# A change to a kernel

A Trainium2 kernel in Tile for eight cores. Each change is traced through the code before it is run; then its result is given, and at the end why.

## The inputs

From the reference program:

~~~python
D_MODEL = 1024
BATCH = 1
SEQ = 1024
DEPTH = 2
N_MEM = 256
D_MAIN = D_MODEL
N_POOL_GROUPS = 4
POOL_WINDOWS = (2, 4, 8, 16)
POOL_GROUP = D_MAIN // N_POOL_GROUPS
FOX_HEADS = 16
FOX_HEAD_DIM = D_MAIN // FOX_HEADS
MEM_HEADS = 4
MEM_HEAD_DIM = 128
D_MEM = MEM_HEADS * MEM_HEAD_DIM
D_MIX = D_MAIN + D_MEM
D_IN = 2 * D_MIX
N_A = DEPTH // 2
N_B = DEPTH - N_A
Q_BLOCK = 128
ALPHA = (2 * DEPTH) ** 0.25
BETA = (8 * DEPTH) ** -0.25
LN_EPS = 1e-5
kernel_name = "yoco_pool_fox_memory_deepnorm"
_drawn_inputs = setup_float32
def setup_float32(seed: int = 0) -> dict:
    key = jax.random.key(0)
    ks = jax.random.split(key, 12)
    x = jax.random.normal(ks[0], (BATCH, SEQ, D_MODEL), jnp.float32)
    mem = jax.random.normal(ks[1], (BATCH, N_MEM, D_MODEL), jnp.float32)
    w_in = jax.random.normal(ks[2], (DEPTH, D_MODEL, D_IN), jnp.float32) * D_MODEL ** -0.5
    w_mem_kv = jax.random.normal(ks[3], (DEPTH, D_MODEL, 2 * D_MEM), jnp.float32) * D_MODEL ** -0.5
    w_out = jax.random.normal(ks[4], (DEPTH, D_MIX, D_MODEL), jnp.float32) * (D_MIX ** -0.5 * BETA)
    ln_g = 1.0 + 0.02 * jax.random.normal(ks[5], (DEPTH, D_MODEL), jnp.float32)
    ln_b = 0.02 * jax.random.normal(ks[6], (DEPTH, D_MODEL), jnp.float32)
    pool_w = jax.random.normal(ks[7], (N_A, N_POOL_GROUPS, POOL_GROUP, POOL_GROUP), jnp.float32) * POOL_GROUP ** -0.5
    pool_scale = 1.0 + 0.1 * jax.random.normal(ks[8], (N_A, D_MAIN), jnp.float32)
    w_kv_shared = jax.random.normal(ks[9], (D_MODEL, 2 * D_MAIN + FOX_HEADS), jnp.float32) * D_MODEL ** -0.5
    b_forget = jax.random.uniform(ks[10], (FOX_HEADS,), jnp.float32, 1.0, 5.0)
    return {"x": x, "mem": mem, "w_in": w_in, "w_mem_kv": w_mem_kv, "w_out": w_out,
            "ln_g": ln_g, "ln_b": ln_b, "pool_w": pool_w, "pool_scale": pool_scale,
            "w_kv_shared": w_kv_shared, "b_forget": b_forget}
def setup_float32(seed=0):
    import zlib
    import numpy as np
    out = dict(_drawn_inputs(seed))
    spreads = {}
    factors = {'mem': 3.305,
     'w_mem_kv': 3.125,
     'pool_scale': 4.015,
     'b_forget': 22.04,
     'w_kv_shared': 3.273}
    for name, (base, spread) in spreads.items():
        noise = np.random.default_rng([zlib.crc32(name.encode()), seed]).standard_normal(out[name].shape)
        drawn = base * np.exp(spread * noise) if base else spread * noise
        out[name] = __import__('jax').numpy.asarray(drawn.astype(out[name].dtype))
    for name, factor in factors.items():
        out[name] = (out[name] * factor).astype(out[name].dtype)
    return out
def setup_inputs():
    return {k: jnp.asarray(v).astype(jnp.bfloat16) for k, v in setup_float32(0).items()}
~~~

## The kernel

This version passes the check below. Parts that the changes do not touch are left out, as marked.

~~~python
import ml_dtypes
import numpy as np
import concourse.bass as bass
from concourse import mybir
bf = mybir.dt.bfloat16
f32 = mybir.dt.float32
f32r = mybir.dt.float32r
ALU = mybir.AluOpType
ACT = mybir.ActivationFunctionType
AX = mybir.AxisListType
D = 1024
ALPHA = 4.0 ** 0.25
EPS = 1e-5
NEG = -1e30
MEM_SCALE = 128.0 ** -0.5
# ... lines 16 to 33 left out
def _pair_table():
    p = np.arange(128)[:, None]
    q = np.arange(128)[None, :]
    same, other = (p == q).astype(np.float32), (np.abs(p - q) == 64).astype(np.float32)
    t = np.concatenate([0.5 * (same + other), 0.5 * (same - other)], axis=1)
    return t.astype(ml_dtypes.bfloat16)
def kernel(tc, ins, outs):
    nc = tc.nc
    bands_d = nc.inline_tensor(_band_table(), name="bands")
    pair_d = nc.inline_tensor(_pair_table(), name="pairs")
    with (
        tc.sbuf_pool(name="const", bufs=1) as P,
        tc.sbuf_pool(name="work", bufs=2) as W,
        tc.sbuf_pool(name="pt", bufs=16) as PT,
        tc.psum_pool(name="psa", bufs=4) as PA,
        tc.psum_pool(name="psb", bufs=2) as PB,
        tc.manual_schedule(),
    ):
        _body(tc, nc, ins, outs, bands_d, pair_d, P, W, PT, PA, PB)
class Plan:
# ... lines 54 to 111 stand in the diff
    rmem1 = P.tile([128, 2, 4, 64], bf, name="rmem1")
    og = [[P.tile([128, 8, 256], bf, name=f"og{a}{i}") for i in range(2)] for a in range(2)]
    def wcols(src, off, n):
        return src[:, bass.ds(off, n)].rearrange("(c p) n -> p c n", p=128)
    def load(eng, name, src, off, n, tag=None):
        t = P.tile([128, 8, n], bf, name=name, tag=tag or name)
        eng.dma_start(out=t[:], in_=wcols(src, off, n))
# ... lines 119 to 126 left out
    w_mk, w_mv, w_qm, w_gm = [None] * 2, [None] * 2, [None] * 2, [None] * 2
    w_u = load(ACTE, "w_u", w_in[0], g * 256, 256)
    xT = P.tile([128, 8, 512], bf, name="xT")
# ... lines 130 to 133 left out
    w_qm[0] = load(SP, "w_qm0", w_in[0], 1024 + g * 128, 128)
    xh = P.tile([16, 1024], bf, name="xh")
    POOL.dma_start(out=xh[:], in_=x[0, bass.ds(r * 496, 16), :])
    band = P.tile([128, 288], bf, name="band")
    POOL.dma_start(out=band[:], in_=bands_d[bass.ds(pid, 1), :, :].rearrange("o p n -> (o p) n"))
# ... lines 139 to 144 left out
    w_gm[0] = load(SP, "w_gm0", w_in[0], 2560 + g * 128, 128)
    w_mv[0] = load(SP, "w_mv0", w_mkv[0], 512 + g * 128, 128)
    ones = P.tile([128, 128], f32, name="ones")
# ... lines 148 to 158 left out
    ident = P.tile([128, 128], bf, name="ident")
    POOL.tensor_copy(ident[:], identf[:])
    vecs = P.tile([32, 128], bf, name="vecs")
    POOL.memset(vecs[:], 0.0)
    POOL.dma_start(out=vecs[0:8, :], in_=ins["ln_g"][0].rearrange("(c p) -> c p", p=128))
    POOL.dma_start(out=vecs[8:16, :], in_=ins["ln_b"][0].rearrange("(c p) -> c p", p=128))
    POOL.dma_start(
        out=vecs[16:18, :], in_=ins["pool_scale"][0, bass.ds(g * 256, 256)].rearrange("(c p) -> c p", p=128)
# ... lines 167 to 172 stand in the diff
    a_hi = float(ml_dtypes.bfloat16(ALPHA))
    a_lo = float(ml_dtypes.bfloat16(ALPHA - a_hi))
    POOL.tensor_scalar(a_id[:, 0, :], identf[:], a_hi, None, ALU.mult)
    POOL.tensor_scalar(a_id[:, 1, :], identf[:], a_lo, None, ALU.mult)
    def load_wout(l, groups):
        t = P.tile([128, 12, 1024], bf, name=f"w_out{l}")
        src = w_out[l].rearrange("(c p) n -> p c n", p=128)
        for eng, a, b in groups:
            eng.dma_start(out=t[:, a:b, :], in_=src[:, a:b, :])
# ... lines 182 to 192 stand in the diff
            s = cc.sems[sems[key]]
            inc = cc.remote_dma_broadcast_einops(out, in_, remote_sem=s, **kw)
            return lambda: cc.wait_inc(s, inc, acquire=[out])
        v_aug = P.tile([128, 8, 2, 65], bf, name="v_aug")
        POOL.memset(v_aug[:, :, :, 64:65], 2.0)
# ... lines 198 to 201 left out
        for t in range(4):
            DVE.memset(q_aug[t][64:128, :, :], 0.0)
            DVE.memset(q_aug[t][64:68, :, :], 1.0)
# ... lines 205 to 212 stand in the diff
            return PA.tile([128, 512], dt, name=name, tag="a")
        def warm(n):
            ps = pa("ps_warm")
            for _ in range(n):
                PE.matmul(ps[:], lhsT=zeros[:, 0:128], rhs=zeros[:], start=True, stop=True)
        def pb(name):
            return PB.tile([128, 1024], f32, name=name, tag="b")
        def gate_tanh(ps):
            t = W.tile([128, 512], bf, name="gate_t", tag="gate_t")
            ACTE.activation(t[:], ps, ACT.Tanh, scale=0.5)
            return t
        def gate_mul(t, ps, name, tag):
            o = P.tile([128, 512], bf, name=name, tag=tag)
            DVE.scalar_tensor_tensor(o[:], t[:], 1.0, ps, ALU.add, ALU.mult)
            return o
        def mem_k(l):
            mkT = P.tile([128, 256], f32r, name=f"mkT{l}", tag="mkT")
            ps = pa("ps_mk")
# ... lines 231 to 234 left out
        def mem_v(l):
            mv = P.tile([128, 2, 128], bf, name=f"mv{l}", tag="mv")
# ... lines 237 to 245 left out
        def mem_q(l, rhs):
# ... lines 247 to 249 left out
            qT = P.tile([128, 512], f32r, name=f"qmT{l}", tag="qmT")
# ... lines 251 to 257 left out
        def mem_scores(qT, mkT, halves=(0, 1)):
            out = []
            for i in halves:
                S = pb("ps_ms")
                nm = W.tile([128, 2], f32, name="nm", tag="nm")
                sm = W.tile([128, 2], f32, name="sm", tag="sm")
                p = W.tile([128, 2, 256], bf, name="pm", tag="pm")
                for b in range(2):
                    o = (2 * i + b) * 128
                    PE.matmul(S[:, b * 256 : b * 256 + 256], lhsT=qT[:, o : o + 128], rhs=mkT[:], start=True, stop=True)
                DVE.tensor_reduce(
                    nm[:], S[:, 0:512].rearrange("p (b n) -> p b n", b=2), axis=AX.X, op=ALU.max, negate=True
                )
                POOL.tensor_scalar(nm[:], nm[:], MEM_SCALE, None, ALU.mult)
                for b in range(2):
                    ACTE.activation(
                        p[:, b, :], S[:, b * 256 : b * 256 + 256], ACT.Exp, bias=nm[:, b : b + 1],
                        scale=MEM_SCALE, accum_out=sm[:, b : b + 1],
                    )
                out.append((p, sm))
            return out
# ... lines 279 to 301 left out
        ps = pa("ps_zh")
# ... lines 303 to 319 left out
        qT = mem_q(0, xcol0)
        pmT = P.tile([128, 2, 512], bf, name="pmT")
        for j in range(2):
            ps = pa("ps_pm")
            js = slice(j * 128, (j + 1) * 128)
            for b in range(4):
# ... lines 326 to 331 left out
                if b == 0:
                    for c in range(8):
                        PE.matmul(
                            head, lhsT=w_u[:, c, js], rhs=zh[:, c, :], start=False, stop=(c == 7),
                            skip_group_check=True,
                        )
                else:
                    PE.matmul(
                        head, lhsT=u[:, b - 1, js], rhs=band[:, 256:272], start=False, stop=True,
                        skip_group_check=True,
                    )
            (DVE.tensor_copy if j else ACTE.copy)(pmT[:, j, :], ps[:])
        ps = pa("ps_vec", bf)
        PE.transpose(ps[:, 0:32], vecs[:], ident[0:32, 0:32])
        vecT = P.tile([128, 32], f32, name="vecT")
        DVE.tensor_copy(vecT[:, 0:16], ps[:, 0:16])
# ... lines 348 to 373 stand in the diff
        POOL.dma_start(out=wo0[:, 8:12, :], in_=src[:, 8:12, :])
        gate = mem_gate(0, xcol0)
        mem_norm(p)
        mv = mem_v(0)
        zps = [pb(f"ps_z{n}") for n in range(2)]
# ... lines 379 to 387 stand in the diff
        POOL.dma_start(out=w_vf[:, :, 0:128], in_=wcols(kv, 1024 + pid * 128, 128))
        with nc.allow_non_contiguous_dma(reason="two forget columns"):
            POOL.dma_start(out=w_vf[:, :, 128:130], in_=wcols(kv, 2048 + pid * 2, 2))
        w_k = load(POOL, "w_k", kv, pid * 128, 128)
        bfg_b = P.tile([128, 2], bf, name="bfg_b")
# ... lines 393 to 407 stand in the diff
            for i in range(4):
                out0(8 + i, n, from_half(rmem0, i, slice(None)))
            DVE.bn_stats(st[:, n, :], zps[n][:, 0:512])
        warm(9)
        mvr = W.tile([128, 2], f32, name="mvar0", tag="mvar")
        DVE.bn_aggr(mvr[:], st[:].rearrange("p a b -> p (a b)"))
        rs = W.tile([128, 1], f32, name="rs0", tag="rs")
# ... lines 415 to 446 stand in the diff
        def held_load(name, src, off, tag=None):
            t = P.tile([128, 8, 128], bf, name=name, tag=tag or name)
            POOL.tensor_copy(t[0:1, 0, 0:1], xg[0][0:1, 0, 0, 0:1])
            SP.dma_start(out=t[:], in_=wcols(src, off, 128))
            return t
        w_q = held_load("w_q", w_in[1], pid * 128)
        w_g1 = held_load("w_g1", w_in[1], 1536 + pid * 128)
        w_qm[1] = held_load("w_qm1", w_in[1], 1024 + g * 128, tag="w_qm0")
        w_mk[1] = held_load("w_mk1", w_mkv[1], g * 128, tag="w_mk0")
        w_gm[1] = held_load("w_gm1", w_in[1], 2560 + g * 128, tag="w_gm0")
        w_mv[1] = held_load("w_mv1", w_mkv[1], 512 + g * 128, tag="w_mv0")
        pairf = P.tile([128, 2, 128], f32, name="pairf")
# ... lines 459 to 468 left out
        def xrhs(a, c):
            return xg[c // 2][:, 4 * a : 4 * a + 4, c % 2, :]
# ... lines 471 to 506 left out
        pair = P.tile([128, 2, 128], bf, name="pair")
        lnB = P.tile([128, 2, 512], bf, name="lnB")
        wo1 = P.tile([128, 12, 1024], bf, name="w_out1", tag="w_out0")
        xmem = lambda c: xg[c // 2][:, bass.ds(r * 4, 4), c % 2, :]
        T = {}
        hold = lambda: dict(id=-1, eng="PE", end=0.0, readers=[])
        hk, hv = [hold(), hold()], [hold(), hold()]
        plan = Plan({"a": [None, None, hk[0], hk[1]], "b": hv})
        add = plan.add
# ... lines 516 to 544 left out
        def e_rows():
# ... lines 546 to 552 left out
            src = w_out[1].rearrange("(c p) n -> p c n", p=128)
# ... lines 554 to 562 left out
        f1 = add("ACT", 1.55, e_ln, [f0])
        f3 = add("DVE", 0.3, e_lf, [f1])
        f4 = add("PE", 0.35, e_pc, [f3], takes="a")
        f5 = add("DVE", 0.9, e_c3, reads=[f4])
        rows = add("SP", 3.4, e_rows, [f5])
        pair_in = add("NET", 2.5, lambda: None, [rows])
        wo1_in = add("NET", 9.0, lambda: None, [pair_in])
# ... lines 570 to 596 stand in the diff
                        (ACTE.copy if t else DVE.tensor_copy)(
# ... lines 598 to 620 stand in the diff
                PE.matmul(ps[:, 0:256], lhsT=w_mk[1][:, c, :], rhs=memT[:, c, :], start=(c == 0), stop=(c == 7))
        def e_mv():
            T["mv"] = ps = pa("ps_mv")
            for j in range(2):
                for c in range(8):
                    PE.matmul(
# ... lines 627 to 637 stand in the diff
        for i in range(2):
            d = {}
            def e_s(i=i, d=d):
                d["S"] = pb("ps_ms")
# ... lines 642 to 646 left out
            def e_x(d=d):
# ... lines 648 to 651 left out
            def e_n(d=d):
                POOL.tensor_scalar(d["nm"][:], d["nm"][:], MEM_SCALE, None, ALU.mult)
            def e_e(i=i, d=d):
                d["sm"] = W.tile([128, 2], f32, name="sm", tag="sm")
                d["p"] = T["p"][i] = W.tile([128, 2, 256], bf, name="pm", tag="pm")
                for b in range(2):
                    ACTE.activation(
                        d["p"][:, b, :], d["S"][:, b * 256 : b * 256 + 256], ACT.Exp, bias=d["nm"][:, b : b + 1],
                        scale=MEM_SCALE, accum_out=d["sm"][:, b : b + 1],
# ... lines 661 to 675 stand in the diff
            for j in range(2):
                for b in range(4):
                    PE.transpose(
                        T["mt"][j][:, b * 128 : (b + 1) * 128], T["p"][b // 2][:, b % 2, j * 128 : (j + 1) * 128], ident[:]
                    )
        def e_my():
            T["my"] = ps = pa("ps_my")
            for j in range(2):
                PE.matmul(ps[:], lhsT=mv[:, j, :], rhs=pmT[:, j, :], start=(j == 0), stop=(j == 1))
        def e_sendmem():
# ... lines 686 to 702 stand in the diff
            qt, i = b // 2, b % 2
            for h in range(2):
                d = {}
                def e_s(b=b, qt=qt, i=i, h=h, d=d):
                    n = (b + 1) * 128
                    S = d["S"] = pb("ps_s")
                    lq = q_aug[qt][:, h, i * 128 : (i + 1) * 128]
                    for o in range(0, b * 128, 512):
                        e = min(o + 512, b * 128)
                        PE.matmul(S[:, o:e], lhsT=lq, rhs=k_aug[:, h, o:e], start=True, stop=True)
                    PE.matmul(S[:, n - 128 : n], lhsT=lq, rhs=k_aug[:, h, n - 128 : n], start=True, stop=False)
                    PE.matmul(S[:, n - 128 : n], lhsT=ident[:], rhs=mask_s[:], start=False, stop=True)
                def e_x(b=b, qt=qt, i=i, h=h, d=d):
# ... lines 716 to 723 stand in the diff
        for qt in range(4):
            def e_m(qt=qt):
                pm = T["pm", qt] = pa("ps_m")
                for h in range(2):
                    for i in range(2):
                        o = h * 256 + i * 128
                        PE.matmul(
                            pm[64:65, o : o + 128], lhsT=negm[qt][:, h, i : i + 1], rhs=ident[:], start=True, stop=True
# ... lines 732 to 739 stand in the diff
                def e_st(qt=qt, kb=kb, lo=lo):
                    st = T["st", qt, kb] = PA.tile([128, 2, 256], f32, name="ps_st", tag="a")
                    for h in range(2):
                        PE.matmul(
                            st[:, h, lo:256], lhsT=k_aug[:, h, kb * 128 : (kb + 1) * 128],
                            rhs=q_aug[qt][:, h, lo:256], start=True, stop=True,
                        )
                def e_ex(qt=qt, kb=kb, lo=lo):
                    pt = pts[qt, kb] = PT.tile([128, 2, 256], bf, name="pt")
                    ACTE.activation(pt[:, :, lo:256], T["st", qt, kb][:, :, lo:256], ACT.Exp, scale=0.125)
                def e_af(qt=qt, kb=kb, lo=lo):
                    pt = pts[qt, kb]
                    POOL.affine_select(
# ... lines 753 to 762 stand in the diff
                def e_pv(b=b, qt=qt, kbs=kbs):
                    o = T["o", b] = pa("ps_o")
                    i = b % 2
                    for h in range(2):
                        for kb in kbs:
                            PE.matmul(
                                o[:, h * 65 : h * 65 + 65], lhsT=pts[qt, kb][:, h, i * 128 : (i + 1) * 128],
                                rhs=v_aug[:, kb, h, :], start=(kb == kbs[0]), stop=(kb == kbs[-1]),
                            )
                def e_y(b=b):
                    o3 = T["o", b][:, 0:130].rearrange("p (h d) -> p h d", h=2)
                    rc = W.tile([128, 2], f32, name="rc", tag="rc")
                    DVE.reciprocal(rc[:], o3[:, :, 64])
                    yb = T["yb", b] = W.tile([128, 2, 64], bf, name="yb", tag="yb")
                    DVE.tensor_tensor(yb[:], o3[:, :, 0:64], rc[:].unsqueeze(2).to_broadcast([128, 2, 64]), ALU.mult)
                def e_t(b=b):
                    T["yt", b] = pa("ps_yt", bf)
                    PE.transpose(T["yt", b][:, 0:128], T["yb", b][:].rearrange("p h d -> p (h d)"), ident[:])
                def e_o(b=b):
                    bs = slice((b % 4) * 128, (b % 4 + 1) * 128)
                    DVE.tensor_tensor(
# ... lines 784 to 793 stand in the diff
            for n in range(2):
                PE.matmul(
                    zt1[a][64 * n : 64 * n + 64, 0:512], lhsT=lhsT, rhs=wo1[:, i, n * 512 : (n + 1) * 512],
                    start=False, stop=(i == 7), skip_group_check=True,
                )
        def e_send(a):
            got_main1[a] = exchange(f"main1{a}", rmain1[a][:], smain1[a][:], rearrange="R p S f -> S p R f")
# ... lines 801 to 806 stand in the diff
                    PE.matmul(
                        zt[o, (c % 4) * 128 : (c % 4 + 1) * 128], lhsT=x1o[:, a, c, :],
                        rhs=ident[:], start=False, stop=False, skip_group_check=True,
                    )
            else:
                for i in range(4):
                    z_mm(a, rmem1[:, a, i, :], 8 + i)
        def e_main(a, i0):
            for i in range(i0, i0 + 4):
# ... lines 816 to 827 stand in the diff
            st = W.tile([128, 6], f32, name="st1", tag="st1")
            DVE.bn_stats(st[:], zt[:, 0:512])
            mvr = ln[a] = W.tile([128, 2], f32, name="mvar1", tag="mvar")
# ... lines 831 to 863 stand in the diff
                o = n * 512 + i * 256
                SP.dma_start(
# ... lines 866 to 881 stand in the diff
        e_main(1, 4)
# ... lines 883 to 890 stand in the diff
~~~

## The check

Each version is built for the chip and then run in the instruction-level simulator with its race detector on. The run must end, and the outputs must be finite and agree with the reference within bounds. A version can fail by a data race, a semaphore race, a deadlock, NaN or inf, wrong values, a read of memory that it has not written, or a refusal by the build. The simulator fills memory that was never written with NaN and refuses most reads of bytes that still belong to an earlier tile. Tile gives a tile its slot at its first write; tiles of one tag take their slots in the order in which the code first writes them, while other ready work may be reordered; a deadlock over slots is found when the kernel is built. The race detector takes semaphore waits and drains, with what follows from them, as order. Queue order serves between TensorE's matmuls and transposes, except in the row-tile case below; on another engine it does not order a compute instruction's write after an earlier compute instruction's read, whatever the distance. It also counts as data races, when nothing orders them, two engines on one PSUM bank and 32-partition quadrant, reads included; two matmuls from different row tiles of one tiling mode into one bank and quadrant; and two Pool instructions in which different Q7 cores both read or both write the same 16 partitions, the cores being counted from each operand's start partition. A wait on an engine's compute instruction covers its earlier compute instructions. Most reads of SBUF or PSUM bytes last written under another tensor's name are refused, padding included.

## Change 1, to the kernel above

~~~diff
--- before.py
+++ after.py
@@ -54,58 +54,94 @@
     HOP = 0.15
     def __init__(self, rings):
         self.tasks = []
-        self.rings = {k: list(v) for k, v in rings.items()}
-    def add(self, eng, dur, emit, deps=(), rank=0.0, takes=(), reads=()):
+        self.rings = rings
+    def add(self, eng, dur, emit, deps=(), tail=0.0, takes=(), reads=()):
         t = dict(
             id=len(self.tasks), eng=eng, dur=dur, emit=emit, deps=[d for d in deps if d is not None],
-            rank=rank, takes=list(takes), readers=[], end=None,
+            tail=tail, takes=list(takes), readers=[], end=None,
         )
         for r in reads:
             r["readers"].append(t)
             t["deps"].append(r)
         self.tasks.append(t)
         return t
-    def run(self):
-        free, order, left = {}, [], list(self.tasks)
-        while left:
+    def gap(self, d, t):
+        return self.HOP if d["eng"] != t["eng"] else 0.0 if t["eng"] == "PE" else 0.06
+    def levels(self):
+        level = {}
+        for t in reversed(self.tasks):
+            level[t["id"]] = level.get(t["id"], t["tail"]) + t["dur"]
+            for d in t["deps"]:
+                if d["id"] >= 0:
+                    level[d["id"]] = max(level.get(d["id"], d["tail"]), level[t["id"]] + self.gap(d, t))
+        return level
+    def trial(self, rank):
+        for t in self.tasks:
+            t["end"] = None
+        rings = {k: list(v) for k, v in self.rings.items()}
+        free, order, cost = {}, [], 0.0
+        ready, waiting = [], []
+        for t in self.tasks:
+            t["left"] = sum(d["end"] is None for d in t["deps"])
+            (waiting if t["left"] else ready).append(t)
+        users = {}
+        for t in waiting:
+            for d in t["deps"]:
+                if d["end"] is None:
+                    users.setdefault(d["id"], []).append(t)
+        while ready:
             best = None
-            for t in left:
-                if any(d["end"] is None for d in t["deps"]):
-                    continue
+            for t in ready:
                 at = free.get(t["eng"], 0.0)
                 for d in t["deps"]:
-                    at = max(at, d["end"] + (0.07 if d["eng"] == t["eng"] != "PE" else 0.0 if d["eng"] == t["eng"] else self.HOP))
-                ok, used = True, {}
+                    at = max(at, d["end"] + self.gap(d, t))
+                used, ok = {}, True
                 for k in t["takes"]:
-                    held = self.rings[k][used.get(k, 0)]
+                    held = rings[k][used.get(k, 0)]
                     used[k] = used.get(k, 0) + 1
-                    if held is None:
-                        continue
-                    if any(x["end"] is None for x in held["readers"]):
-                        ok = False
-                        break
-                    at = max([at] + [x["end"] + self.HOP for x in held["readers"]])
+                    for x in held["readers"] if held else ():
+                        if x["end"] is None:
+                            ok = False
+                        else:
+                            at = max(at, x["end"] + self.HOP)
                 if ok:
-                    key = (max(at - 0.12, free.get(t["eng"], 0.0)), t["rank"], t["id"])
+                    key = (max(at - 0.12, free.get(t["eng"], 0.0)), -rank[t["id"]])
                     if best is None or key < best[0]:
                         best = (key, at, t)
-            assert best is not None, "no task can start"
+            if best is None:
+                return None, order
             _, at, t = best
             t["end"] = at + t["dur"]
-            free[t["eng"]] = t["end"]
+            cost = max(cost, t["end"] + t["tail"])
+            if t["eng"] != "NET":
+                free[t["eng"]] = t["end"]
             for k in t["takes"]:
-                self.rings[k].pop(0)
-                self.rings[k].append(t)
+                rings[k].pop(0)
+                rings[k].append(t)
             order.append((at, t))
-            left.remove(t)
-        for _, t in order:
+            ready.remove(t)
+            for u in users.get(t["id"], ()):
+                u["left"] -= 1
+                if u["left"] == 0:
+                    ready.append(u)
+        return (cost if len(order) == len(self.tasks) else None), order
+    def run(self, trials=80):
+        level = self.levels()
+        rng = np.random.default_rng(0)
+        best = None
+        for i in range(trials):
+            noise = 1.0 + (0.0 if i == 0 else 0.25) * rng.standard_normal(len(self.tasks))
+            cost, order = self.trial({t["id"]: level[t["id"]] * noise[t["id"]] for t in self.tasks})
+            if cost is not None and (best is None or cost < best[0]):
+                best = (cost, order)
+        for _, t in best[1]:
             t["emit"]()
-        return order
+        return best
 def _body(tc, nc, ins, outs, bands_d, pair_d, P, W, PT, PA, PB):
     x, mem = ins["x"], ins["mem"]
     w_in, w_mkv, w_out, kv = ins["w_in"], ins["w_mem_kv"], ins["w_out"], ins["w_kv_shared"]
     PE, DVE, ACTE, POOL, SP = nc.tensor, nc.vector, nc.scalar, nc.gpsimd, nc.sync
-    rmain0 = P.tile([128, 8, 2, 128], bf, name="rmain0")
+    rmain0 = [P.tile([128, 8, 128], bf, name=f"rmain0{j}") for j in range(2)]
     rmem0 = P.tile([128, 8, 128], bf, name="rmem0")
     xg = [P.tile([128, 8, 2, 128], bf, name=f"xg{i}") for i in range(4)]
     rmain1 = [P.tile([128, 8, 64], bf, name=f"rmain1{a}") for a in range(2)]
@@ -167,6 +203,9 @@
     )
     mask_s = P.tile([128, 128], bf, name="mask_s")
     POOL.tensor_scalar(mask_s[:], tri[:], -NEG, NEG, ALU.mult, ALU.add)
+    epsr = P.tile([128, 2], f32, name="epsr")
+    POOL.memset(epsr[:, 0:1], 0.0)
+    POOL.memset(epsr[:, 1:2], EPS / 128)
     mhalf = P.tile([128, 1], f32, name="mhalf")
     POOL.memset(mhalf[:], -0.5)
     a_id = P.tile([128, 2, 128], bf, name="a_id")
@@ -182,11 +221,11 @@
         return t
     wo0 = load_wout(0, [(SP, 0, 2), (SP, 2, 4), (SP, 4, 6), (SP, 6, 8)])
     sems = {
-        k: i for i, k in enumerate("main0 mem0 ag0 ag1 ag2 ag3 mem1 main10 main11 out00 out01 out10 out11".split())
+        k: i for i, k in enumerate("main00 main01 mem0 ag0 ag1 ag2 ag3 mem1 main10 main11 out00 out01 out10 out11".split())
     }
     with tc.collective(
         replica_groups=[list(range(8))],
-        shared_outs=[rmain0[:], rmem0[:], rmem1[:], *(t[:] for t in (*xg, *rmain1, *og[0], *og[1]))],
+        shared_outs=[rmem0[:], rmem1[:], *(t[:] for t in (*rmain0, *xg, *rmain1, *og[0], *og[1]))],
         sems=len(sems),
     ) as cc:
         def exchange(key, out, in_, tile=None, **kw):
@@ -205,8 +244,9 @@
             DVE.memset(q_aug[t][64:65, :, :], 0.0)
         smem0 = P.tile([128, 8, 128], bf, name="smem0")
         DVE.memset(smem0[:], 0.0)
-        smain0 = P.tile([128, 8, 2, 128], bf, name="smain0")
-        DVE.memset(smain0[:], 0.0)
+        smain0 = [P.tile([128, 8, 128], bf, name=f"smain0{j}") for j in range(2)]
+        for j in range(2):
+            DVE.memset(smain0[j][:], 0.0)
         pre = P.tile([128, 2, 8], f32, name="pre")
         POOL.memset(pre[:, :, 0:1], 0.0)
         def pa(name, dt=f32):
@@ -348,26 +388,26 @@
         DVE.tensor_scalar(vecT[:, 16:18], ps[:, 16:18], 0.5, None, ALU.mult)
         psc = vecT[:, 16:18]
         mkT = mem_k(0)
-        gate0, p = [], []
+        got_main0 = []
         for j in range(2):
             ps = pa("ps_g")
             for c in range(8):
                 PE.matmul(
                     ps[:], lhsT=w_g[:, c, j * 128 : (j + 1) * 128], rhs=xT[:, c, :], start=(c == 0), stop=(c == 7)
                 )
-            gate0.append(gate_mul(gate_tanh(ps[:]), ps[:], f"gate0_{j}", f"gt{j}"))
-            p += mem_scores(qT, mkT, (j,))
-        for j in range(2):
+            gate0 = gate_mul(gate_tanh(ps[:]), ps[:], f"gate0_{j}", f"gt{j}")
+            if j == 0:
+                p = mem_scores(qT, mkT)
             ps = pa("ps_mix")
             for i in range(2):
                 PE.matmul(
                     ps[:], lhsT=pw[:, i, j * 128 : (j + 1) * 128], rhs=pmT[:, i, :], start=(i == 0), stop=(i == 1)
                 )
             DVE.scalar_tensor_tensor(
-                smain0[:, bass.ds(r * 4, 4), j, :], ps[:].rearrange("p (s f) -> p s f", s=4), psc[:, j : j + 1],
-                gate0[j][:].rearrange("p (s f) -> p s f", s=4), ALU.mult, ALU.mult,
+                smain0[j][:, bass.ds(r * 4, 4), :], ps[:].rearrange("p (s f) -> p s f", s=4), psc[:, j : j + 1],
+                gate0[:].rearrange("p (s f) -> p s f", s=4), ALU.mult, ALU.mult,
             )
-        got_main0 = exchange("main0", rmain0[:], smain0[:], rearrange="R p S j f -> S p R j f")
+            got_main0.append(exchange(f"main0{j}", rmain0[j][:], smain0[j][:], rearrange="R p S f -> S p R f"))
         def from_half(buf, gg, *rest):
             return buf[(slice(None), bass.ds(r * 4 + gg, 1), *rest)].rearrange("p a f -> p (a f)")
         src = w_out[0].rearrange("(c p) n -> p c n", p=128)
@@ -379,9 +419,14 @@
         for c in range(8):
             for s in range(2):
                 PE.matmul(
-                    zps[c // 4][:, c % 4 * 128 : (c % 4 + 1) * 128], lhsT=xT[:, c, bass.ds(g * 128, 128)],
-                    rhs=a_id[:, s, :], start=(c % 4 == 0 and s == 0), stop=False, skip_group_check=True,
-                )
+                    zps[c % 2][:, c // 2 * 128 : (c // 2 + 1) * 128], lhsT=xT[:, c, bass.ds(g * 128, 128)],
+                    rhs=a_id[:, s, :], start=(c < 2 and s == 0), stop=False, skip_group_check=True,
+                )
+        def out0(i, n, lhsT):
+            PE.matmul(
+                zps[n][:, 0:512], lhsT=lhsT, rhs=wo0[:, i, :].rearrange("p (c n k) -> p n c k", n=2, k=128)[:, n],
+                start=False, stop=(i == 11), skip_group_check=True,
+            )
         mem_out(0, p, mv, gate, smem0[:, bass.ds(r * 4, 4), :])
         got_mem0 = exchange("mem0", rmem0[:], smem0[:], rearrange="R p S f -> S p R f")
         w_vf = P.tile([128, 8, 130], bf, name="w_vf")
@@ -393,15 +438,11 @@
         POOL.dma_start(
             out=bfg_b[:], in_=ins["b_forget"][bass.ds(pid * 2, 2)].unsqueeze(0).to_broadcast([128, 2])
         )
-        def out0(i, n, lhsT):
-            PE.matmul(
-                zps[n][:, 0:512], lhsT=lhsT, rhs=wo0[:, i, n * 512 : (n + 1) * 512], start=False, stop=(i == 11),
-                skip_group_check=True,
-            )
-        got_main0()
-        for i in range(8):
-            for n in range(2):
-                out0(i, n, from_half(rmain0, i // 2, i % 2, slice(None)))
+        for j in range(2):
+            got_main0[j]()
+            for gg in range(4):
+                for n in range(2):
+                    out0(2 * gg + j, n, from_half(rmain0[j], gg, slice(None)))
         got_mem0()
         st = W.tile([128, 2, 6], f32, name="st0", tag="st")
         for n in range(2):
@@ -415,32 +456,36 @@
         DVE.tensor_scalar(rs[:], mvr[:, 1:2], EPS, None, ALU.add)
         POOL.tensor_tensor(rs[:], rs[:], mhalf[:], ALU.pow)
         nmr = W.tile([128, 1], f32, name="nmr0", tag="nmr")
-        DVE.scalar_tensor_tensor(nmr[:], mvr[:, 0:1], -1.0, rs[:], ALU.mult, ALU.mult)
-        xn = [P.tile([128, 256], bf, name=f"xn{i}") for i in range(4)]
+        DVE.tensor_scalar(nmr[:], mvr[:, 0:1], -1.0, None, ALU.mult)
+        POOL.tensor_tensor(nmr[:], nmr[:], rs[:], ALU.mult)
+        xn = [P.tile([128, 128], bf, name=f"xn{c}") for c in range(8)]
         x1T = [P.tile([128, 2, 128], bf, name=f"x1T{i}") for i in range(4)]
-        order = (0, 2, 1, 3)
+        order = (0, 1, 2, 3)
+        got_ag = {}
+        def norm0(c):
+            src = zps[c % 2][:, c // 2 * 128 : (c // 2 + 1) * 128]
+            if c % 2 == 0:
+                DVE.tensor_scalar(xn[c][:], src, mvr[:, 0:1], rs[:], ALU.subtract, ALU.mult)
+            else:
+                ACTE.activation(xn[c][:], src, ACT.Identity, bias=nmr[:], scale=rs[:])
+        def flip0(c):
+            ps = pa("ps_x1", bf)
+            PE.transpose(ps[:, 0:128], xn[c][:], ident[:])
+            out = x1T[c // 2][:, c % 2, :]
+            if c % 2 == 0:
+                DVE.tensor_scalar(out, ps[:, 0:128], vecT[:, c : c + 1], vecT[:, 8 + c : 9 + c], ALU.mult, ALU.add)
+            else:
+                ACTE.activation(
+                    out, ps[:, 0:128], ACT.Identity, bias=vecT[:, 8 + c : 9 + c], scale=vecT[:, c : c + 1]
+                )
+        norm0(0)
+        norm0(1)
         for i in order:
-            src = zps[i // 2][:, i % 2 * 256 : (i % 2 + 1) * 256]
-            if i < 2:
-                DVE.tensor_scalar(xn[i][:], src, rs[:], nmr[:], ALU.mult, ALU.add)
-            else:
-                ACTE.activation(xn[i][:], src, ACT.Identity, bias=nmr[:], scale=rs[:])
-        got_ag = {}
-        for i in order:
-            ps = pa("ps_x1", bf)
-            for j in range(2):
-                PE.transpose(ps[:, j * 128 : (j + 1) * 128], xn[i][:, j * 128 : (j + 1) * 128], ident[:])
-            for j in range(2):
-                c = 2 * i + j
-                src = ps[:, j * 128 : (j + 1) * 128]
-                if i < 2:
-                    DVE.tensor_scalar(
-                        x1T[i][:, j, :], src, vecT[:, c : c + 1], vecT[:, 8 + c : 9 + c], ALU.mult, ALU.add
-                    )
-                else:
-                    ACTE.activation(
-                        x1T[i][:, j, :], src, ACT.Identity, bias=vecT[:, 8 + c : 9 + c], scale=vecT[:, c : c + 1]
-                    )
+            if i < 3:
+                norm0(2 * i + 2)
+                norm0(2 * i + 3)
+            flip0(2 * i)
+            flip0(2 * i + 1)
             got_ag[i] = exchange(f"ag{i}", xg[i][:], x1T[i][:], repeat="R p c f -> S p R c f")
         for i in order:
             got_ag[i]()
@@ -570,27 +615,29 @@
         def e_k(eng, t, h):
             eng(k_aug[0:64, h, t * 512 : (t + 1) * 512], psk[t][h * 64 : h * 64 + 64, :])
         kev = [
-            add("DVE", 0.6, lambda h=h: e_k(DVE.tensor_copy, 0, h), rank=0.1, reads=[hk[0]]) for h in range(2)
-        ] + [add("ACT", 0.48, lambda h=h: e_k(ACTE.copy, 1, h), rank=0.1, reads=[hk[1]]) for h in range(2)]
+            add("DVE", 0.6, lambda h=h: e_k(DVE.tensor_copy, 0, h), reads=[hk[0]]) for h in range(2)
+        ] + [add("ACT", 0.48, lambda h=h: e_k(ACTE.copy, 1, h), reads=[hk[1]]) for h in range(2)]
         def e_v():
             for ps, b0, nb in vsets:
                 ACTE.copy(
                     v_aug[:, b0 : b0 + nb, :, 0:64],
                     ps.rearrange("p (b n) -> p b n", n=130)[:, :, 0:128].rearrange("p b (h d) -> p b h d", h=2),
                 )
-        vev = add("ACT", 1.0, e_v, rank=0.2, reads=hv)
-        def proj(key, w, rhs, rank):
+        vev = add("ACT", 1.0, e_v, reads=hv)
+        def proj(key, w, rhs):
             def e(half):
                 if half == 0:
                     T[key] = pa(f"ps_{key}")
                 for c in corder[4 * half : 4 * half + 4]:
                     PE.matmul(T[key][:], lhsT=w()[:, c, :], rhs=rhs(c), start=(c == corder[0]), stop=(c == corder[-1]))
-            a = add("PE", 1.05, lambda: e(0), rank=rank, takes="a")
-            b = add("PE", 1.05, lambda: e(1), rank=rank - 0.01, reads=[a])
+            a = add("PE", 1.05, lambda: e(0), takes="a")
+            b = add("PE", 1.05, lambda: e(1), reads=[a])
             return a, b
+        e0 = P.tile([1, 1], f32, name="e0")
+        table = add("ACT", 1.4, lambda: ACTE.activation(e0[:], ones[0:1, 0:1], ACT.Exp), [f1, vev, *kev])
         qev = [[], [], [], []]
         for t in range(2):
-            a, b = proj(f"q{t}", lambda: w_q, lambda c, t=t: xrhs(t, c), -1.0 + 0.2 * t)
+            a, b = proj(f"q{t}", lambda: w_q, lambda c, t=t: xrhs(t, c))
             for i in range(2):
                 for h in range(2):
                     def e(t=t, i=i, h=h):
@@ -598,23 +645,23 @@
                             q_aug[2 * t + i][0:64, h, :], T[f"q{t}"][h * 64 : h * 64 + 64, i * 256 : (i + 1) * 256]
                         )
                     qev[2 * t + i].append(
-                        add("ACT" if t else "DVE", 0.3, e, [b], rank=0.05 + 0.1 * (2 * t + i), reads=[a])
-                    )
-        def gate_tasks(key, w, rhs, rank, tag):
-            a, b = proj(key, w, rhs, rank)
+                        add("ACT" if t else "DVE", 0.3, e, [b], reads=[a])
+                    )
+        def gate_tasks(key, w, rhs, tag):
+            a, b = proj(key, w, rhs)
             def e_t():
                 T[key + "t"] = gate_tanh(T[key][:])
             def e_m():
                 T[key + "g"] = gate_mul(T[key + "t"], T[key][:], f"gate_{key}", tag)
-            t = add("ACT", 0.5, e_t, [b], rank=rank, reads=[a])
-            return add("DVE", 0.62, e_m, [t], rank=rank, reads=[a])
-        g1 = [gate_tasks(f"g1{t}", lambda: w_g1, lambda c, t=t: xrhs(t, c), 1.3 + 1.1 * t, f"gt{t}") for t in range(2)]
-        gm = gate_tasks("gm", lambda: w_gm[1], xmem, 1.6, "gtm")
-        a, b = proj("qm", lambda: w_qm[1], xmem, 1.2)
+            t = add("ACT", 0.5, e_t, [b, table], reads=[a])
+            return add("DVE", 0.62, e_m, [t], reads=[a])
+        g1 = [gate_tasks(f"g1{t}", lambda: w_g1, lambda c, t=t: xrhs(t, c), f"gt{t}") for t in range(2)]
+        gm = gate_tasks("gm", lambda: w_gm[1], xmem, "gtm")
+        a, b = proj("qm", lambda: w_qm[1], xmem)
         qmT = P.tile([128, 512], f32r, name="qmT1", tag="qmT")
         mkT = P.tile([128, 256], f32r, name="mkT1", tag="mkT")
         mv = P.tile([128, 2, 128], bf, name="mv1", tag="mv")
-        qmev = add("DVE", 0.6, lambda: DVE.tensor_copy(qmT[:], T["qm"][:]), [b], rank=1.2, reads=[a])
+        qmev = add("ACT", 0.5, lambda: ACTE.copy(qmT[:], T["qm"][:]), [b], reads=[a])
         def e_mk():
             T["mk"] = ps = pa("ps_mk")
             for c in range(8):
@@ -627,11 +674,11 @@
                         ps[:, j * 128 : (j + 1) * 128], lhsT=memT[:, c, j * 128 : (j + 1) * 128],
                         rhs=w_mv[1][:, c, :], start=(c == 0), stop=(c == 7),
                     )
-        a = add("PE", 1.05, e_mk, rank=1.1, takes="a")
-        mkev = add("ACT", 0.3, lambda: ACTE.copy(mkT[:], T["mk"][:, 0:256]), rank=1.1, reads=[a])
-        a = add("PE", 1.05, e_mv, rank=1.7, takes="a")
+        a = add("PE", 1.05, e_mk, takes="a")
+        mkev = add("ACT", 0.3, lambda: ACTE.copy(mkT[:], T["mk"][:, 0:256]), reads=[a])
+        a = add("PE", 1.05, e_mv, takes="a")
         mvev = add(
-            "ACT", 0.3, lambda: ACTE.copy(mv[:].rearrange("p j d -> p (j d)"), T["mv"][:, 0:256]), rank=1.7, reads=[a]
+            "ACT", 0.3, lambda: ACTE.copy(mv[:].rearrange("p j d -> p (j d)"), T["mv"][:, 0:256]), reads=[a]
         )
         norm = []
         T["p"] = [None, None]
@@ -661,15 +708,17 @@
                     )
             def e_r(d=d):
                 DVE.reciprocal(d["sm"][:], d["sm"][:])
+            def e_q(d=d):
                 for b in range(2):
-                    DVE.tensor_scalar(
+                    POOL.tensor_scalar(
                         d["p"][:, b, :], d["p"][:, b, :], d["sm"][:, b : b + 1], 0.5, ALU.mult, ALU.mult
                     )
-            a = add("PE", 0.3, e_s, [qmev, mkev], rank=1.4, takes="b")
-            b = add("DVE", 0.6, e_x, rank=1.4, reads=[a])
-            c = add("POOL", 0.2, e_n, [b], rank=1.4)
-            b = add("ACT", 0.95, e_e, [c], rank=1.4, reads=[a])
-            norm.append(add("DVE", 0.65, e_r, [b], rank=1.8))
+            a = add("PE", 0.3, e_s, [qmev, mkev], takes="b")
+            b = add("DVE", 0.6, e_x, reads=[a])
+            c = add("POOL", 0.2, e_n, [b])
+            b = add("ACT", 0.95, e_e, [c, table], reads=[a])
+            b = add("DVE", 0.1, e_r, [b])
+            norm.append(add("POOL", 0.8, e_q, [b]))
         pmT = P.tile([128, 2, 512], bf, name="pmT1", tag="pmTm")
         def e_mt():
             T["mt"] = [pa(f"ps_mt{j}", bf) for j in range(2)]
@@ -686,17 +735,17 @@
             T["got_mem1"] = exchange(
                 "mem1", rmem1[:].rearrange("p r g f -> p (r g) f"), smem1[:], rearrange="R p S f -> S p R f"
             )
-        a = add("PE", 0.6, e_mt, norm, rank=1.85, takes="aa")
-        b = add("DVE", 0.35, lambda: DVE.tensor_copy(pmT[:, 0, :], T["mt"][0][:]), rank=1.85, reads=[a])
-        c = add("ACT", 0.48, lambda: ACTE.copy(pmT[:, 1, :], T["mt"][1][:]), rank=1.85, reads=[a])
+        a = add("PE", 0.6, e_mt, norm, takes="aa")
+        b = add("DVE", 0.35, lambda: DVE.tensor_copy(pmT[:, 0, :], T["mt"][0][:]), reads=[a])
+        c = add("ACT", 0.48, lambda: ACTE.copy(pmT[:, 1, :], T["mt"][1][:]), reads=[a])
         a["readers"] = [b, c]
-        a = add("PE", 0.55, e_my, [b, c, mvev], rank=1.85, takes="a")
+        a = add("PE", 0.55, e_my, [b, c, mvev], takes="a")
         b = add(
             "DVE", 0.6,
             lambda: DVE.tensor_tensor(smem1[:].rearrange("p s f -> p (s f)"), T["my"][:], T["gmg"][:], ALU.mult),
-            [gm], rank=1.85, reads=[a],
+            [gm], reads=[a],
         )
-        sendmem = add("POOL", 0.1, e_sendmem, [b], rank=1.85)
+        sendmem = add("POOL", 0.1, e_sendmem, [b])
         memhere = add("NET", 1.3, lambda: T["got_mem1"](), [sendmem])
         smax = [[], [], [], []]
         for b in range(8):
@@ -716,8 +765,8 @@
                     DVE.tensor_reduce(
                         negm[qt][:, h, i : i + 1], d["S"][:, 0 : (b + 1) * 128], axis=AX.X, op=ALU.max, negate=True
                     )
-                a = add("PE", 0.066 * (b + 2), e_s, [rows, *qev[qt], *kev], rank=qt, takes="b")
-                smax[qt].append(add("DVE", 0.1 + 0.134 * (b + 1), e_x, rank=qt, reads=[a]))
+                a = add("PE", 0.066 * (b + 2), e_s, [rows, *qev[qt], *kev], takes="b")
+                smax[qt].append(add("DVE", 0.1 + 0.134 * (b + 1), e_x, reads=[a]))
         def kb_order(qt):
             return [2 * qt + 1, 2 * qt] + list(range(2 * qt))
         pts, yt_done, last_st = {}, [], None
@@ -732,8 +781,8 @@
                         )
             def e_mc(qt=qt):
                 ACTE.copy(q_aug[qt][64:65, :, :], T["pm", qt][64:65, :].rearrange("p (h q) -> p h q", h=2))
-            a = add("PE", 0.3, e_m, smax[qt], rank=qt + 0.1, takes="a")
-            mrow = add("ACT", 0.5, e_mc, rank=qt + 0.1, reads=[a])
+            a = add("PE", 0.3, e_m, smax[qt], takes="a")
+            mrow = add("ACT", 0.5, e_mc, reads=[a])
             ready = {}
             for kb in kb_order(qt):
                 lo = 128 if kb == 2 * qt + 1 else 0
@@ -753,10 +802,10 @@
                         out=pt[:, :, lo : lo + 128], in_=pt[:, :, lo : lo + 128], pattern=[[0, 2], [1, 128]],
                         base=0, channel_multiplier=-1, compare_op=ALU.is_ge, fill=0.0,
                     )
-                a = add("PE", 0.14 if lo else 0.27, e_st, [mrow], rank=qt + 0.2, takes="a")
-                b = add("ACT", 0.28 if lo else 0.5, e_ex, rank=qt + 0.2, reads=[a])
+                a = add("PE", 0.14 if lo else 0.27, e_st, [mrow], takes="a")
+                b = add("ACT", 0.28 if lo else 0.5, e_ex, reads=[a])
                 if kb >= 2 * qt:
-                    b = add("POOL", 0.4, e_af, [b], rank=qt + 0.2)
+                    b = add("POOL", 0.4, e_af, [b])
                 ready[kb] = b
             for b in (2 * qt, 2 * qt + 1):
                 kbs = [k for k in kb_order(qt) if k <= b]
@@ -784,10 +833,10 @@
                         smain1[b // 4][:].rearrange("p s f -> p (s f)")[:, bs], T["yt", b][:, 0:128],
                         T[f"g1{b // 4}g"][:, bs], ALU.mult,
                     )
-                a = add("PE", 0.08 * len(kbs), e_pv, [vev, *(ready[k] for k in kbs)], rank=qt + 0.3, takes="a")
-                y = add("DVE", 0.45, e_y, rank=qt + 0.3, reads=[a])
-                a = add("PE", 0.07, e_t, [y], rank=qt + 0.3, takes="a")
-                yt_done.append(add("DVE", 0.15, e_o, [g1[b // 4]], rank=qt + 0.3, reads=[a]))
+                a = add("PE", 0.08 * len(kbs), e_pv, [vev, *(ready[k] for k in kbs)], takes="a")
+                y = add("DVE", 0.45, e_y, reads=[a])
+                a = add("PE", 0.07, e_t, [y], takes="a")
+                yt_done.append(add("DVE", 0.15, e_o, [g1[b // 4]], reads=[a]))
         got_main1, zt1 = {}, {}
         all_s = [t for q in smax for t in q]
         def z_mm(a, lhsT, i):
@@ -801,6 +850,7 @@
         def e_prep(a, part):
             if part == 0:
                 zt = zt1[a] = pb(f"ps_z1{a}")
+                PE.matmul(zt[:, 512:514], lhsT=ones[:], rhs=epsr[:], start=True, stop=False, skip_group_check=True)
                 PE.matmul(zt[:, 0:512], lhsT=zeros[:, 0:128], rhs=zeros[:], start=True, stop=False, skip_group_check=True)
                 for c in range(8):
                     o = slice(64 * (c // 4), 64 * (c // 4) + 64)
@@ -816,12 +866,14 @@
                 z_mm(a, rmain1[a][:, i, :], i)
         prep, sends, zdone = [], [], []
         for a in range(2):
-            p0 = add("PE", 0.8, lambda a=a: e_prep(a, 0), all_s, rank=2.4 + a, takes="b")
-            prep.append(add("PE", 1.05, lambda a=a: e_prep(a, 1), [p0, memhere, wo1_in], rank=2.4 + a, reads=[p0]))
-            sends.append(add("POOL", 0.1, lambda a=a: e_send(a), yt_done[4 * a : 4 * a + 4], rank=1.5 + a))
+            p0 = add("PE", 0.8, lambda a=a: e_prep(a, 0), all_s, takes="b")
+            prep.append(add("PE", 1.05, lambda a=a: e_prep(a, 1), [p0, memhere, wo1_in], reads=[p0]))
+            sends.append(
+                add("POOL", 0.1, lambda a=a: e_send(a), yt_done[4 * a : 4 * a + 4], tail=a * 15.0)
+            )
         here = add("NET", 1.3, lambda: got_main1[0](), [sends[0]])
-        m0 = add("PE", 1.05, lambda: e_main(0, 0), [prep[0], here], rank=2.5)
-        m1 = add("PE", 1.05, lambda: e_main(0, 4), [m0], rank=2.5)
+        m0 = add("PE", 1.05, lambda: e_main(0, 0), [prep[0], here])
+        m1 = add("PE", 1.05, lambda: e_main(0, 4), [m0])
         s3s, ln, outs_a = {}, {}, {}
         def f_stats(a):
             zt = zt1[a]
@@ -831,33 +883,30 @@
             DVE.bn_aggr(mvr[:], st[:])
         def f_pair(a):
             zt, mvr = zt1[a], ln[a]
-            PE.matmul(zt[:, 512:514], lhsT=pairf[:, 0, :], rhs=mvr[:], start=True, stop=True)
+            PE.matmul(zt[:, 512:514], lhsT=pairf[:, 0, :], rhs=mvr[:], start=False, stop=True, skip_group_check=True)
             PE.matmul(zt[:, 514:516], lhsT=pairf[:, 1, :], rhs=mvr[:], start=True, stop=True, skip_group_check=True)
         def f_var(a):
             s3 = s3s[a] = W.tile([128, 4], f32, name="s3", tag="s3")
             DVE.tensor_copy(s3[:], zt1[a][:, 512:516])
-            rs = ln[a] = W.tile([128, 2], f32, name="rs1", tag="rs1")
-            DVE.scalar_tensor_tensor(rs[:, 0:1], s3[:, 2:3], s3[:, 2:3], s3[:, 1:2], ALU.mult, ALU.add)
-            DVE.tensor_scalar(rs[:, 0:1], rs[:, 0:1], EPS, None, ALU.add)
+            rs = ln[a] = W.tile([128, 1], f32, name="rs1", tag="rs1")
+            DVE.scalar_tensor_tensor(rs[:], s3[:, 2:3], s3[:, 2:3], s3[:, 1:2], ALU.mult, ALU.add)
         def f_rs(a):
-            rs = ln[a]
-            POOL.tensor_tensor(rs[:, 0:1], rs[:, 0:1], mhalf[:], ALU.pow)
-            DVE.scalar_tensor_tensor(rs[:, 1:2], s3s[a][:, 0:1], -1.0, rs[:, 0:1], ALU.mult, ALU.mult)
+            POOL.tensor_tensor(ln[a][:], ln[a][:], mhalf[:], ALU.pow)
         def f_xn(a, i):
-            if i == 0:
+            if a not in outs_a:
                 outs_a[a] = (
                     [W.tile([128, 256], bf, name=f"hb{j}", tag=f"hb{j}") for j in range(2)],
                     [W.tile([128, 256], bf, name=f"o1{j}", tag=f"o1{j}") for j in range(2)],
                 )
-            rs = ln[a]
-            ACTE.activation(
-                outs_a[a][0][i][:], zt1[a][:, i * 256 : (i + 1) * 256], ACT.Identity, bias=rs[:, 1:2], scale=rs[:, 0:1]
+            cs = slice(i * 256, (i + 1) * 256)
+            DVE.scalar_tensor_tensor(
+                outs_a[a][0][i][:], zt1[a][:, cs], s3s[a][:, 0:1], lnB[:, 0, cs], ALU.subtract, ALU.mult
             )
         def f_out(a, i):
             hb, o1 = outs_a[a][0][i], outs_a[a][1][i]
-            cs = slice(i * 256, (i + 1) * 256)
-            DVE.tensor_tensor(o1[:], hb[:], lnB[:, 0, cs], ALU.mult)
-            DVE.tensor_tensor(o1[:], o1[:], lnB[:, 1, cs], ALU.add)
+            DVE.scalar_tensor_tensor(
+                o1[:], hb[:], ln[a][:], lnB[:, 1, i * 256 : (i + 1) * 256], ALU.mult, ALU.add
+            )
         def f_send(a, i):
             exchange(f"out{a}{i}", og[a][i][:], outs_a[a][1][i][:], repeat="R p f -> S p R f")()
             for n in range(2):
@@ -866,16 +915,17 @@
                     out=outs[0][0, a * 512 : (a + 1) * 512, o : o + 256].rearrange("(s t) d -> t s d", s=8),
                     in_=og[a][i][64 * n : 64 * n + 64, :, :],
                 )
-        pairf_t = add("DVE", 0.2, lambda: DVE.tensor_copy(pairf[:], pair[:]), [wo1_in], rank=2.0)
-        t = add("DVE", 0.85, lambda: f_stats(0), [m1], rank=2.6)
-        t = add("PE", 0.35, lambda: f_pair(0), [t, pairf_t], rank=2.6)
-        t = add("DVE", 0.35, lambda: f_var(0), [t], rank=2.6)
-        t = add("POOL", 0.9, lambda: f_rs(0), [t], rank=2.6)
+        pairf_t = add("DVE", 0.2, lambda: DVE.tensor_copy(pairf[:], pair[:]), [wo1_in])
+        t = add("DVE", 0.85, lambda: f_stats(0), [m1])
+        t = add("PE", 0.35, lambda: f_pair(0), [t, pairf_t])
+        t1 = add("DVE", 0.35, lambda: f_var(0), [t])
+        t = add("POOL", 0.7, lambda: f_rs(0), [t1])
         for i in range(2):
-            t2 = add("ACT", 0.4, lambda i=i: f_xn(0, i), [t], rank=2.6)
-            t3 = add("DVE", 0.5, lambda i=i: f_out(0, i), [t2], rank=2.6)
-            add("POOL", 0.1, lambda i=i: f_send(0, i), [t3], rank=2.6)
+            t2 = add("DVE", 0.35, lambda i=i: f_xn(0, i), [t1])
+            add("DVE", 0.35, lambda i=i: f_out(0, i), [t, t2], tail=13.0)
         plan.run()
+        for i in range(2):
+            f_send(0, i)
         got_main1[1]()
         warm(5)
         e_main(1, 0)
@@ -883,8 +933,9 @@
         f_stats(1)
         f_pair(1)
         f_var(1)
+        for i in range(2):
+            f_xn(1, i)
         f_rs(1)
         for i in range(2):
-            f_xn(1, i)
             f_out(1, i)
             f_send(1, i)
~~~

### Trace

1. The diff, hunk by hunk.
- `Plan`: ranks are replaced by critical-path levels, 80 noisy trials and a kept best order. `NET` no longer serialises, and rings are copied per trial.
- `rmain0`, `smain0`: two `[128, 8, 128]` tiles each, semaphores `main00`/`main01`, separate sends and waits.
- `epsr` `[128, 2]` f32 is new.
- Layer 0: gate, mix and send per `j`. `zps` holds even chunks in `[0]` and odd chunks in `[1]`; `wo0` columns are permuted, `xn` becomes eight tiles, and `order` is (0,1,2,3).
- Layer 1: `e0` and `table`; `qmev` on ScalarE; `e_q` on Pool; an eps matmul in bank 1 of `zt`; new `f_xn`, `f_out`, `f_rs`; the sends of half 0 come after `plan.run()`.

2. Does `trial` count dependencies correctly? `t["left"]` counts every unfinished occurrence in `deps`, and `users` receives `t` once per occurrence, so a duplicate is decremented as often as it is counted. Holds have `end=0.0` and `id=-1`; `levels` skips them through `d["id"] >= 0`. `levels` goes in reverse over tasks created after their deps, so each level is final when used. `ready.remove(t)` compares dicts, but `id` is the first key and differs, so no cyclic comparison starts. `a["readers"] = [b, c]` is set before `run`. This closes.

3. Do the rings match PSUM? For "aa", `used` gives heads 0 and 1, then two pops and two appends, as `e_mt` makes two `pa` tiles. For "b" there are two slots. `p0` has only `prep` as modelled reader, while the real `zt1[0]` lives until `f_xn(0, 1)`. Question: can another "b" tile come after `p0(0)` and push `p0(1)` into its slot? If `p0(1)` could take only that slot, it would hang: `p0(1)` on PE would wait for a release after `m0`, which follows on PE.

4. `p0` depends on `all_s`, so all 16 `ps_s` come first. Only the two `ps_ms` tiles could follow. Their level runs through `memhere`, `prep`, `m0`, `m1`, the statistics and tail 13: about 28. A score task runs through `yt_done` to a send with tail 15: about 21. The memory chain thus normally leads, and the scores also wait for `rows`, which is an SP task of 3.4 after the f chain. `p0` needs the last of 16 scores and their DVE maxima in ring turns. Noise of 25% may reorder neighbours, but would have to hold `ps_ms` back past all 16. Such an order delays `memhere` and loses on cost, or returns None if both `ps_ms` follow both `p0`. Not proved impossible, but unlikely.

5. W-pool slots are not in the plan. `gate_t` has 2 slots and three gates; `yb` has 2 and eight uses. With `t1`, `t2`, `t3` on ScalarE back to back, the third tanh waits for `gate_mul` of the first. At 0.5 per tanh, `e_m` of the first is startable about 0.15 after `t1` ends, before `t3` starts, so the start-time key normally emits it earlier. A busy DVE may move it behind; that alone is only a wait, since `gate_mul` needs just `t1`. A cycle would need a DVE task between them that depends on ScalarE work behind `t3`. For `yb`, the third `e_y` waits for a transpose whose PE predecessors would have to depend on DVE work behind it. These residual risks remain; the unprinted order cannot be computed.

6. Split exchange. `smain0[j]` is zeroed by DVE over all 8 slots, then slots `r*4..r*4+3` get `[128, 4, 128]`. `rearrange="R p S f -> S p R f"` is the form of `mem0`. The reads: j=0 takes i=0,2,4,6; j=1 takes 1,3,5,7, from `from_half(rmain0[j], gg, ...)`. Formerly i had group `i // 2` and j `i % 2`; `2 * gg + j` is the same. Separate semaphores mean neither wait can be met by the other's increments. The key list has 14 names and `sems=len(sems)`. Both receive tiles are in `shared_outs`. Closes.

7. `zps`. c=0 starts bank `zps[0]`, c=1 starts `zps[1]`, both with s=0. Then c=2 writes `zps[0]` columns 128:256 without start: bits clear, overwrite; s=1 adds. Last, c=7 is `zps[1]` 384:512. The Trainium skill's PSUM page says a first_mm clears the whole 2 KiB bank's bits and later groups in disjoint columns overwrite; that is the pattern. For n=1, `"p (c n k) -> p n c k"` picks columns 128:256, 384:512, 640:768, 896:1024, chunks 1,3,5,7. The moving operand is `[128, 4, 128]`, 512 elements. Stop stays at i=11. Statistics over both banks do not depend on column order.

8. `norm0`/`flip0`. In `norm0` DVE reads only `zps[0]` and ScalarE only `zps[1]`, so these reads of the two engines share no bank. (z−mean)·rs and z·rs + (−mean·rs) agree. `nmr` is written by DVE, then multiplied on Pool after `rs` is raised to −0.5; both Pool operands start at partition 0, so each core reads its own lanes. First trip: `xn0`–`xn3` then flips 0,1 and ag0. Last: no norm, flips 6,7 and ag3. Each `x1T[i]` has both halves written before its exchange. Each transpose fills an even run of 128 bf16.

9. Eps by matmul. `ones` (its fill is in left-out lines) times `epsr` gives columns (0, 128·EPS/128) = (0, EPS) if it holds ones. It uses `start=True` in bank 1 (columns 512:514); the zero matmul uses bank 0. Would later writes lose it? `prep` and `e_main` write 0:512 only. `f_pair` adds to 512:514 with bits set, then 514:516 with start clears bits but not data. `s3` is (mean, var+EPS, half difference, unused), and `rs` = difference² + var + EPS. The eps is counted once. Matching fp32 operands; closes.

10. New final arithmetic. `f_xn`: one PSUM input, one SBUF input `lnB`, pointer `s3`; then `hb*rs + lnB[1]`. This equals (z−mean)·rs·g + b. All operands start at partition 0, so the quadrant hang is absent. `f_xn` before `f_rs` is safe because it does not read `rs`. `outs_a` is created by whichever half comes first.

11. Other moves. `ACTE.copy` into f32r is also used for `mkT`. `e_q` on Pool has SBUF operands only, and its fp32 `sm` comes from `e_r`. `e0` is written and never read; `table` follows `f1`, `vev`, `kev`. `mem_scores` for both halves uses two "b" slots and two each of `nm`, `sm`, `pm`, as before. `f_send(0, i)` after the plan reads `o1` tiles that its tasks have written; `got_main1[1]` follows `sends[1]`. Closes.

12. Weighing. The riskiest new access is the accumulation onto 512:514; "start=False" after the `ones` matmul in that bank closes it. Ring orders from the noisy search are the only open point, pointing at a deadlock if any. Nothing printed fails on a definite schedule, so a pass is forecast.

Verdict before the run: it passes the check (chance of passing: 73 in 100).

### Result

The version deadlocked.

~~~text
concourse.bass_interp.DeadlockException: Deadlock detected!
Tile yb_1298 (needed by I-1299, InstTensorTensor from kernel.py::826) is waiting for a slot of tag 'yb' (without tag= or offset=, a tile's tag is its name) of pool 'work' (bufs=2); all of that tag's slots are held by yb_1258, yb_1277.
If the tiles on a line above must be live at the same time, raise bufs= for their tag or give some of them another tag.
Core 0, ins I-1309, InstReciprocal from kernel.py::824 deadlocked waiting for instruction I-1299, InstTensorTensor from kernel.py::826 to start in instruction I-1309
Core 0, ins I-1311, InstTensorTensor from kernel.py::826 deadlocked waiting for instruction I-1309, InstReciprocal from kernel.py::824 to complete in instruction I-1311
Core 0, ins I-1311, InstTensorTensor from kernel.py::826 deadlocked waiting for instruction I-1299, InstTensorTensor from kernel.py::826 to start in instruction I-1311
Core 0, ins I-1313, InstMatmult from kernel.py::829 deadlocked waiting for instruction I-1311, InstTensorTensor from kernel.py::826 to complete in instruction I-1313
Core 0, ins I-1315, InstMatmult from kernel.py::829 deadlocked waiting for instruction I-1299, InstTensorTensor from kernel.py::826 to complete in instruction I-1315
Core 0, ins I-1315, InstMatmult from kernel.py::829 deadlocked waiting for instruction I-1313, InstMatmult from kernel.py::829 to start in instruction I-1315
Core 0, ins I-1316, InstTensorTensor from kernel.py::832 deadlocked waiting for instruction I-1313, InstMatmult from kernel.py::829 to complete in instruction I-1316
Core 0, ins I-1316, InstTensorTensor from kernel.py::832 deadlocked waiting for instruction I-1311, InstTensorTensor from kernel.py::826 to start in instruction I-1316
Core 0, ins I-1317, InstMatmult from kernel.py::844 deadlocked waiting for instruction I-1315, InstMatmult from kernel.py::829 to start in instruction I-1317
Core 0, ins I-1318, InstMatmult from kernel.py::844 deadlocked wa
~~~

## Trying a fix

Step 5's `yb` cycle: I-1299 needs a slot held by yb_1258 or yb_1277, while transposes I-1313 and I-1315 wait for I-1311 and I-1299; the message is cut. Eight tiles avoid starving `e_t`. The plan also lacks the `gate_t`, `pt` and late `zt1` lifetimes.

~~~diff
--- before.py
+++ after.py
@@ -557,5 +557,5 @@
         hold = lambda: dict(id=-1, eng="PE", end=0.0, readers=[])
         hk, hv = [hold(), hold()], [hold(), hold()]
-        plan = Plan({"a": [None, None, hk[0], hk[1]], "b": hv})
+        plan = Plan({"a": [None, None, hk[0], hk[1]], "b": hv, "g": [None] * 2, "p": [None] * 16})
         add = plan.add
         def e_f():
@@ -654,6 +654,6 @@
             def e_m():
                 T[key + "g"] = gate_mul(T[key + "t"], T[key][:], f"gate_{key}", tag)
-            t = add("ACT", 0.5, e_t, [b, table], reads=[a])
-            return add("DVE", 0.62, e_m, [t], reads=[a])
+            t = add("ACT", 0.5, e_t, [b, table], takes="g", reads=[a])
+            return add("DVE", 0.62, e_m, reads=[a, t])
         g1 = [gate_tasks(f"g1{t}", lambda: w_g1, lambda c, t=t: xrhs(t, c), f"gt{t}") for t in range(2)]
         gm = gate_tasks("gm", lambda: w_gm[1], xmem, "gtm")
@@ -784,5 +784,5 @@
             a = add("PE", 0.3, e_m, smax[qt], takes="a")
             mrow = add("ACT", 0.5, e_mc, reads=[a])
-            ready = {}
+            ready, own = {}, {}
             for kb in kb_order(qt):
                 lo = 128 if kb == 2 * qt + 1 else 0
@@ -804,5 +804,5 @@
                     )
                 a = add("PE", 0.14 if lo else 0.27, e_st, [mrow], takes="a")
-                b = add("ACT", 0.28 if lo else 0.5, e_ex, reads=[a])
+                b = own[kb] = add("ACT", 0.28 if lo else 0.5, e_ex, takes="p", reads=[a])
                 if kb >= 2 * qt:
                     b = add("POOL", 0.4, e_af, [b])
@@ -823,5 +823,5 @@
                     rc = W.tile([128, 2], f32, name="rc", tag="rc")
                     DVE.reciprocal(rc[:], o3[:, :, 64])
-                    yb = T["yb", b] = W.tile([128, 2, 64], bf, name="yb", tag="yb")
+                    yb = T["yb", b] = P.tile([128, 2, 64], bf, name=f"yb{b}")
                     DVE.tensor_tensor(yb[:], o3[:, :, 0:64], rc[:].unsqueeze(2).to_broadcast([128, 2, 64]), ALU.mult)
                 def e_t(b=b):
@@ -834,5 +834,8 @@
                         T[f"g1{b // 4}g"][:, bs], ALU.mult,
                     )
-                a = add("PE", 0.08 * len(kbs), e_pv, [vev, *(ready[k] for k in kbs)], takes="a")
+                a = add(
+                    "PE", 0.08 * len(kbs), e_pv, [vev, *(ready[k] for k in kbs)], takes="a",
+                    reads=[own[k] for k in kbs],
+                )
                 y = add("DVE", 0.45, e_y, reads=[a])
                 a = add("PE", 0.07, e_t, [y], takes="a")
@@ -867,5 +870,5 @@
         prep, sends, zdone = [], [], []
         for a in range(2):
-            p0 = add("PE", 0.8, lambda a=a: e_prep(a, 0), all_s, takes="b")
+            p0 = add("PE", 0.8, lambda a=a: e_prep(a, 0), [*all_s, *norm], takes="b")
             prep.append(add("PE", 1.05, lambda a=a: e_prep(a, 1), [p0, memhere, wo1_in], reads=[p0]))
             sends.append(
~~~

Eight separate `yb` tiles remove every slot wait between `e_y` and `e_t`, for 1.5 KiB more per partition. The rings "g" and "p" keep the third gate and the last four of twenty `pt` tiles behind real releases, and `norm` keeps `ps_ms` ahead of both `zt1` tiles. Risks are the SBUF total, which left-out lines hide, trials that return None, and a race or value fault that the deadlock hid. These leave a pass likely. Chance of passing: 75 in 100.

The patched version passed the check.

The run confirms that the deadlock is gone; the patched version was not run on a chip. Eight `yb` tiles cure that fault for 1.5 KiB more per partition. The rings "g" and "p" and the added `norm` dependencies were not tested alone. `norm` adds order: part 0 of `e_prep` is now emitted after both `e_q` tasks.

## Why change 1 failed

Tag `yb` had two slots outside `rings`, so nothing in the plan made an early `e_t` precede a third `e_y`. The old kernel had no more slots: its key, led by the start time, then `rank=qt + 0.3` for `e_y` and `e_t` alike, then `t["id"]`, gave an order that fitted. The start time still leads the new key, but the noisy critical-path rank replaced the rest, and nothing else protected those lines. The transposes I-1313 and I-1315, which wait for I-1311 and I-1299, stand on PE ahead of the transposes of the two held tiles, none of which appears in the printed list.

On a chip. The build stops while the instructions are being ordered, so no program exists and nothing reaches a chip.

The trace in hindsight. Step 5 reached the place and left it open, but did not ask what could meet its condition: another block's `e_t` suffices, since no dependency orders `e_t` between blocks. It also never compared the old and new sort keys. Step 12 then called ring orders the only open point, which left out tag `yb`, a tag outside `rings`.

Step 4 gave scores a level of about 21 through the send with tail 15. That fits the second half only; `sends[0]` alone is near 20 through `m0`, `m1` and tail 13, so first-half scores stand several units higher.

Step 5's other open concern, `gate_t` with two slots and three gates, was not reported. Step 5 also left out tag `pt`, outside `rings` too, with 16 slots for 20 tiles (2, 4, 6 and 8 over the four `qt`); the printed message does not name it either. The patched version models both as rings. Whether either tag would have stopped this build was not run.

To carry over. When a change rewrites the ordering of a manually scheduled kernel, list every rotating pool tag its tasks write and count slots against uses. For any tag that the scheduler does not model, ask whether a writer that needs a used slot can be emitted ahead of the reader that frees it on the same engine, or whether work that waits for the writer can stand ahead of that reader on another.
